# A change to a kernel

A Trainium2 kernel in Tile. Each change is traced through the code before it is run; then its result is given, and at the end why.

## The inputs

From the reference program:

~~~python
D_MODEL = 1024
BATCH = 1
SEQ = 2048
DEPTH = 1
GLA_HEADS = 4
GLA_DK = 64
GLA_DV = 128
GLA_QK_WIDTH = GLA_HEADS * GLA_DK
GLA_WIDTH = GLA_HEADS * GLA_DV
GATE_RANK = 16
GATE_NORMALIZER = 16.0
CHUNK = 64
CONV_WIDTH = D_MODEL // 2
CONV_GROUPS = 8
CONV_K = 3
MIX_WIDTH = GLA_WIDTH + CONV_WIDTH
D_FF = int(math.ceil(8 * D_MODEL / 3 / 256) * 256)
NORM_EPS = 1e-6
COL_Q = GLA_QK_WIDTH
COL_K = GLA_QK_WIDTH
COL_V = GLA_WIDTH
COL_G = GLA_WIDTH
COL_A = GATE_RANK
COL_CB = CONV_WIDTH
COL_CC = CONV_WIDTH
COL_CH = CONV_WIDTH
IN_COLS = COL_Q + COL_K + COL_V + COL_G + COL_A + COL_CB + COL_CC + COL_CH
kernel_name = "hymba_gla_shortconv_block"
_drawn_inputs = setup_inputs
def setup_inputs(seed: int = 0) -> dict:
    key = jax.random.key(seed)
    ks = jax.random.split(key, 16)
    f32 = jnp.float32
    n = lambda k, shape, scale: (jax.random.normal(k, shape, f32) * scale)
    return {
        "x": n(ks[0], (BATCH, SEQ, D_MODEL), 1.0),
        "norm1_g": 1.0 + n(ks[1], (DEPTH, D_MODEL), 0.02),
        "w_in": n(ks[2], (DEPTH, D_MODEL, IN_COLS), D_MODEL ** -0.5),
        "w_gate_up": n(ks[3], (DEPTH, GATE_RANK, GLA_QK_WIDTH), GATE_RANK ** -0.5),
        "b_gate": n(ks[4], (DEPTH, GLA_QK_WIDTH), 0.01),
        "gla_norm_g": 1.0 + n(ks[5], (DEPTH, GLA_DV), 0.02),
        "conv_w": n(ks[6], (DEPTH, CONV_K, CONV_WIDTH), CONV_K ** -0.5),
        "w_out": n(ks[7], (DEPTH, MIX_WIDTH, D_MODEL), MIX_WIDTH ** -0.5),
        "norm2_g": 1.0 + n(ks[8], (DEPTH, D_MODEL), 0.02),
        "w_ffn_gate": n(ks[9], (DEPTH, D_MODEL, D_FF), D_MODEL ** -0.5),
        "w_ffn_up": n(ks[10], (DEPTH, D_MODEL, D_FF), D_MODEL ** -0.5),
        "w_ffn_down": n(ks[11], (DEPTH, D_FF, D_MODEL), D_FF ** -0.5),
        "norm_f_g": 1.0 + n(ks[12], (D_MODEL,), 0.02),
    }
def setup_inputs(seed=0):
    import zlib
    import numpy as np
    out = dict(_drawn_inputs(seed))
    spreads = {}
    factors = {'b_gate': 8.0, 'gla_norm_g': 6.834, 'norm2_g': 4.98, 'norm_f_g': 2.887}
    for name, (base, spread) in spreads.items():
        noise = np.random.default_rng([zlib.crc32(name.encode()), seed]).standard_normal(out[name].shape)
        drawn = base * np.exp(spread * noise) if base else spread * noise
        out[name] = __import__('jax').numpy.asarray(drawn.astype(out[name].dtype))
    for name, factor in factors.items():
        out[name] = (out[name] * factor).astype(out[name].dtype)
    return out
~~~

## The kernel

This version passes the check below. Parts that the changes do not touch are left out, as marked.

~~~python
# ... lines 1 to 5 stand in the diff
from concourse import mybir
from concourse._compat import with_exitstack
from concourse.masks import make_identity
F32 = mybir.dt.float32
F32R = mybir.dt.float32r
U32 = mybir.dt.uint32
I32 = mybir.dt.int32
AF = mybir.ActivationFunctionType
ALU = mybir.AluOpType
PSUM = bass.MemoryType.PSUM
DRAM = bass.MemoryType.DRAM
P = 128
D = 1024
SEQ = 2048
PB = 512
NB = SEQ // PB
KD = D // P
PT = PB // P
HEADS = 4
# ... lines 25 to 27 left out
LAST_GROUP = GROUPS[-1]
EARLY = 7
EPS = 1e-6
PRODUCTS = [
    ("A11", "B11"), ("S1", "T1"), ("S2", "T2"), ("A12", "B21"),
    ("S3", "T3"), ("S4", "B22"), ("A22", "T4"),
# ... lines 34 to 36 left out
C_G1, C_G2, C_GF, C_BG, C_GN, C_CW = 0, 8, 16, 24, 26, 27
N_SMALL = 39
@with_exitstack
def tile_hymba_block(ctx, tc, x, xt, win, wa, wgu, wout, wffn, wdown, wdown_first, small, out):
    nc = tc.nc
    act, dve, pool, pe = nc.scalar, nc.vector, nc.gpsimd, nc.tensor
    def pool_of(name, bufs, **kw):
        return ctx.enter_context(tc.tile_pool(name=name, bufs=bufs, **kw))
    const = pool_of("const", 1)
    opp = pool_of("opp", 28)
    rawp = pool_of("rawp", 2)
    wqp = pool_of("wqp", 4)
    tp = pool_of("tp", 9)
    tiny = pool_of("tiny", 2)
# ... lines 51 to 53 left out
    mixer = mixing.enter_context(tc.tile_pool(name="mixer", bufs=1))
    mtiny = mixing.enter_context(tc.tile_pool(name="mtiny", bufs=2))
    bx = [mixing.enter_context(tc.tile_pool(name="bx", bufs=11)), None]
    ident = const.tile([P, P], F32, name="ident")
    make_identity(nc, ident)
    ones = const.tile([P, P], F32, name="ones")
# ... lines 60 to 76 left out
    carry = mixer.tile([P, HEADS, P], F32, name="carry")
# ... lines 78 to 86 left out
    s_kq, s_d, s_v, s_g = scratch("sk", 4), scratch("sd", 2), scratch("sv", 4), scratch("sg", 4)
# ... lines 88 to 90 left out
    s_act = [
        [
            {
                n: made_ahead(f"sa{half}_{m}_{n}", n)
                for n in ("B11", "B12", "B21", "B22", "T1", "T2", "T3", "T4")
# ... lines 96 to 98 left out
        for half in range(2)
    ]
    s_h2 = {n: [dram.tile([P, PB], F32, name=f"sf{n}_{k}") for k in range(4)] for n in LATER}
    s_h2p = {
        n: [made_ahead(f"sh{n}_{k}", n) for k in range(4)] for _, n in PRODUCTS
    }
    s_h1 = {
        n: [made_ahead(f"si{n}_{k}", n) for k in range(4)] for _, n in PRODUCTS
    }
    def col(c):
        return sml[:, c : c + 1]
    def bank(name="mm"):
        return ps.tile([P, PB], F32, name=name, tag="mm")
    def tt(name):
        return tp.tile([P, PB], F32, name=name, tag="t")
    def bt(name, shape=(P, PB)):
        return bx[0].tile(list(shape), F32, name=name, tag="b")
    def load(dst, src):
        return nc.sync.dma_start(dst, src)
    def store(dst, src):
# ... lines 119 to 132 stand in the diff
    def rsqrt(y, v, l, y0):
        act.activation(l, v, AF.Ln)
        e = act.activation(y0, l, AF.Exp, scale=-0.5)
        newton(y, v, l, y0)
        return e
    def newton(y, v, l, y0):
        dve.tensor_tensor(l, y0, y0, ALU.mult)
        dve.scalar_tensor_tensor(l, l, -0.5, v, ALU.mult, ALU.mult)
        dve.scalar_tensor_tensor(y, l, 1.5, y0, ALU.add, ALU.mult)
    def column_rstd(ssq, n, rb=None):
        rb = ssq if rb is None else rb
        tot = bank("tot")
        pe.matmul(tot[:], ones[:], ssq[:], start=True, stop=True)
        finish_rstd(rb, tot, n)
        return rb
    def position_rstd(n, *sums, into=()):
        s, rb = bank("rs"), bank("rb_ps")
        tot, v, l = [s[:, i * PT : (i + 1) * PT] for i in range(3)]
        y = tiny.tile([P, PT], F32, name="py", tag="py")[:]
        for t in range(PT):
            for i, ssq in enumerate(sums):
# ... lines 154 to 157 left out
        dve.tensor_scalar(v, tot, 1.0 / n, EPS, ALU.mult, ALU.add)
        rsqrt_by_exponent(v, l, y)
        rep = bt("rep", (P, PT, P))
# ... lines 161 to 163 left out
        for dst in (rb, *into):
# ... lines 165 to 167 left out
    def rsqrt_by_exponent(v, l, y):
        li = l.bitcast(I32)
        dve.tensor_scalar(li, v.bitcast(I32), 1, None, ALU.arith_shift_right)
        dve.tensor_scalar(y.bitcast(I32), li, -1, 0x5F3759DF, ALU.mult, ALU.add)
        for _ in range(3):
            dve.tensor_tensor(l, v, y, ALU.mult)
            dve.scalar_tensor_tensor(l, l, -0.5, y, ALU.mult, ALU.mult)
            dve.scalar_tensor_tensor(y, l, 1.5, y, ALU.add, ALU.mult)
    last_rep = []
    def finish_rstd(v, tot, n, rb=None):
        l, y0 = bt("l"), bt("y0")
# ... lines 179 to 191 left out
    def tick():
        pace[0] += 1
        if pace[0] % 2 == 0 or hurry:
            step()
        elif ahead and pace[0] % 4 == 1:
            next(ahead[0], None)
    def in_turn(one, *others):
        for other in others:
            for _ in other:
                yield
                if next(one, True) is None:
                    yield
        yield from one
# ... lines 205 to 207 left out
    def pause(n):
        for _ in range(n):
            yield
# ... lines 211 to 217 left out
    def no_operands():
        return {b: [] for _, b in PRODUCTS}
    def combine(src, g, rb, put):
        order = [kj for k in range(4) for kj in ((k, 0), (k, 1), (k + 4, 1), (k + 4, 0))]
        ahead = deque()
        def fetch():
            if order:
                k, j = order.pop(0)
                h = bt("h")
                load(h[:], src(k, j))
                ahead.append((k, j, h))
        def quad():
            k, j, h = ahead.popleft()
            fetch()
            return scaled(col(g + k), rb[j], h)
        fetch()
        fetch()
        for k in range(4):
            b11 = quad()
            put("B11", k, b11)
            yield
            b12, t1 = quad(), bt("t1")
            pool.tensor_tensor(t1[:], b12[:], b11[:], ALU.subtract)
            put("T1", k, t1)
            yield
            b22 = quad()
            pool.tensor_tensor(t1[:], b22[:], t1[:], ALU.subtract)
            put("T2", k, t1)
            yield
            pool.tensor_tensor(b12[:], b22[:], b12[:], ALU.subtract)
            put("T3", k, b12)
            yield
            b21 = quad()
            put("B21", k, b21)
            yield
            pool.tensor_tensor(t1[:], b21[:], t1[:], ALU.subtract)
            put("T4", k, t1)
# ... lines 255 to 331 stand in the diff
        if halves:
            h = halves.pop()
        else:
            h = wqp.tile([P, 2, PB], F32R, name="wq", tag="wq")
            if n == PB // 2:
                halves.append(h[:, :, n:])
            h = h[:, :, 0:n]
        split(src, h[:, 0, :], h[:, 1, :])
        return h
    def raw_weights(src):
        n = src.shape[-1]
        raw = rawp.tile([P, 4 * PB], F32, name="raw", tag="raw")[:, 0 : 4 * n]
# ... lines 344 to 351 stand in the diff
        w = {"A11": weight_quarter(a11)}
        pool.tensor_tensor(s1, a21, a22, ALU.add)
# ... lines 354 to 365 stand in the diff
        n = len(op)
        c = slice(k * P, (k + 1) * P)
        wh, wl = w[:, 0, c], w[:, 1, c]
        xh, xl = op[k][:, 0, :], op[k][:, 1, :]
# ... lines 370 to 377 stand in the diff
                split(y[:], o[:, 0, :], o[:, 1, :])
        unsplit.clear()
        def mul(i, o=None):
            first = o is None
            o = bank() if first else o
            n, m = PRODUCTS[i]
            for k in range(len(ops[m])):
                product_step(o, w[n], ops[m], k, first)
            tick()
            return o
        def plus(t, o):
            dve.tensor_tensor(t[:], o[:], t[:], ALU.add)
            return t
        def copied(name, o, at):
            if onto is not None:
                return plus(onto[at], o)
            t = tt(name) if into is None else into[at]
            last_out[:] = [act.activation(t[:], o[:], AF.Copy)]
            return t
        oa = mul(0)
        c11 = copied("c11", oa, (0, 0))
        ob = mul(1)
        c22 = copied("c22", ob, (1, 1))
        mul(2, oa)
        c12 = copied("c12", oa, (0, 1))
        plus(c11, mul(3))
        mul(4, oa)
        plus(c22, oa)
        mul(5, ob)
        plus(c12, ob)
        mul(6, oa)
        if into is not None or onto is not None:
            copied("c21", oa, (1, 0))
        return [(0, 0, c11, False), (1, 1, c22, False), (0, 1, c12, False), (1, 0, oa, True)]
    def settled(c, in_psum):
        if not in_psum:
            return c
        s = tt("c11")
        act.activation(s[:], c[:], AF.Copy)
        return s
    last_silu = []
    def silu(c, in_psum):
        s = tt("sg") if in_psum else c
        last_silu[:] = [act.activation(s[:], c[:], AF.Silu)]
        return s
    def row_stats(b):
        ssq = mtiny.tile([P, PT, 2], F32, name="ssq", tag="ssq")
        def fetch(t):
            xs = [bt("xn") for _ in range(2)]
            for e, xn in enumerate(xs):
                r0 = b * PB + t * P
                load(xn[:], x[r0 : r0 + P, e * PB : (e + 1) * PB])
            return xs
        nxt = fetch(0)
        yield
        for t in range(PT):
            xs = nxt
            if t + 1 < PT:
                nxt = fetch(t + 1)
            with behind(last_out or unit_splits):
                for e, xn in enumerate(xs):
                    act.activation(xn[:], xn[:], AF.Square, accum_out=ssq[:, t, e : e + 1])
# ... lines 440 to 513 stand in the diff
        load(raw[:], wa)
# ... lines 515 to 533 stand in the diff
                store(s_h1[n][k][:], h[:])
                return
            hi, lo = [bx[0].tile([P, PB], F32R, name=e, tag="b") for e in ("hi", "lo")]
            split(h[:], hi[:], lo[:])
# ... lines 538 to 544 stand in the diff
        ops = no_operands()
        for _, n in PRODUCTS:
            ops[n] = [(load_whole if n in WHOLE else load_pair)(p) for p in src[n]]
        return ops
    def load_whole(src):
        o = opp.tile([P, 2, PB], F32R, name="op", tag="op")
        load(o[:, 1, :].bitcast(F32), src[:])
        split(o[:, 1, :].bitcast(F32), o[:, 0, :], o[:, 1, :])
        return o
    def load_pair(src):
        o = opp.tile([P, 2, PB], F32R, name="op", tag="op")
        load(o[:].bitcast(F32), src[:])
        return o
    def second_factor():
        low = slice(64, 96)
        factor = carry.rearrange("p h c -> p (h c)")
        with tc.issue_after(last_hi[0].ins):
            act.activation(wgu_sb[:], factor[0:96, 0:256], AF.Copy)
        dve.tensor_tensor(
            wgu_sb[low, :], factor[low, 0:256], wgu_sb[low, :].bitcast(F32), ALU.subtract
        )
        dve.memset(carry[:], 0.0)
    def gate(half, ops):
        a = bank("a_ps")
        names = "B11", "T1", "B21", "B22"
        for n in names:
            for k in range(4):
                q = {"B11": 3 * k + 1, "T1": 3 * k, "B21": 2 * k + 13, "B22": 2 * k + 12}[n]
                w = wa_sb[:, 32 * q : 32 * q + P]
                for e in range(2):
                    pe.matmul(
                        a[:], w, ops[n][k][:, e, :], start=(n, k, e) == ("B11", 0, 0),
                        stop=n == "B22" and k == 3 and e == 1, skip_group_check=True,
                    )
        stacks = []
        if half == 0:
            second_factor()
        for j in range(2):
            stack = bx[0].tile([96, PB], F32R, name="a_sb", tag="b")
            r, low = [slice(32 * n, 32 * n + 32) for n in (j, 1 - j)]
            act.activation(stack[r, :], a[r, :], AF.Copy)
            act.activation(stack[64:96, :], a[r, :], AF.Copy)
            dve.tensor_tensor(stack[low, :], a[r, :], stack[r, :].bitcast(F32), ALU.subtract)
            stacks.append(stack)
        yield
        for j in range(2):
            small = decays[2 * half + j] = [
                mtiny.tile([P, 2, PT], F32, name=n, tag=n, bufs=4) for n in ("em", "dn", "el")
            ]
            for i in range(2):
                z = bank("z")
                pe.matmul(
                    z[:], wgu_sb[:, i * P : (i + 1) * P], stacks[j][:], start=True, stop=True
                )
                forget_gate(2 * half + j, i, z, *small)
                yield
    def forget_gate(b, i, z, em, dn, el):
        bg = col(C_BG + i)
        t1, t2 = bt("g1"), bt("g2")
        act.activation(t1[:], z[:], AF.Abs, bias=bg)
        dve.tensor_scalar(t2[:], z[:], bg, 0.0, ALU.add, ALU.min)
        act.activation(t1[:], t1[:], AF.Exp, scale=-1.0)
        act.activation(t1[:], t1[:], AF.Ln, bias=one_t)
        dve.tensor_tensor(t2[:], t2[:], t1[:], ALU.subtract)
        for t in range(PT):
            s = slice(t * P, (t + 1) * P)
            dve.tensor_tensor_scan(t1[:, s], ones[:], t2[:, s], 0.0, ALU.mult, ALU.add)
        bs = t1.rearrange("p (a b) -> p a b", b=P)
        dd = t2.rearrange("p (a b) -> p a b", b=P)
        act.activation(em[:, i, :], bs[:, :, 63], AF.Exp, scale=1.0 / 16.0)
        dve.tensor_tensor(dd, bs, bs[:, :, 63:64].to_broadcast([P, PT, P]), ALU.subtract)
# ... lines 616 to 637 stand in the diff
            for r, j, c, p in next(units):
                store(s_g[2 * half + j][i0 + r][:], silu(c, p)[:])
        background.append(gla_half(half))
        for i0 in (0, 2):
            cc = {(r, j): settled(c, p) for r, j, c, p in next(units)}
            ch = {(r, j): c for r, j, c, _ in next(units)}
            for r in range(2):
                i = i0 + r
                left = halo[:, i, :]
                for j in range(2):
                    s = tp.tile([P, PB + 2], F32, name="u", tag="t")
                    dve.tensor_tensor(s[:, 2:], ch[r, j][:], cc[r, j][:], ALU.mult)
                    act.activation(s[:, 0:2], left, AF.Copy)
                    left = s[:, PB : PB + 2]
                    y = cc[r, j]
                    act.activation(y[:], s[:, 0:PB], AF.Copy, scale=col(C_CW + i))
                    for n in (1, 2):
                        dve.scalar_tensor_tensor(
                            y[:], s[:, n : n + PB], col(C_CW + 4 * n + i), y[:], ALU.mult, ALU.add
                        )
                if half == 0:
                    act.activation(halo[:, i, :], left, AF.Copy)
            for r, j, c, _ in next(units):
                y = cc[r, j]
                dve.tensor_tensor(y[:], c[:], y[:], ALU.mult)
                hi = tp.tile([P, PB], F32R, name="hi", tag="t")
                split(y[:], hi[:], y[:].bitcast(F32R))
                dst = s_mix[2 * half + j][i0 + r]
                store(dst[:, 0, :], hi[:].bitcast(F32))
                store(dst[:, 1, :], y[:])
    def gla_half(half):
        chunks = [(b, t) for b in (2 * half, 2 * half + 1) for t in range(PT)]
        with tc.issue_after(last_silu[0].ins):
            tables = act.preload_act_table_set("natural_log_exp_and_others")
# ... lines 672 to 689 left out
    done = set()
# ... lines 691 to 693 left out
        for dst, src in ((kq, s_kq[b]), (e[:, 2:4, :], s_d[b]), (vt, s_v[b]), (g, s_g[b])):
# ... lines 695 to 726 left out
    def gla_outputs(b, t, kq, kt, v, g):
        first = b == 0 and t == 0
        _, dn, el = decays[b]
# ... lines 730 to 734 left out
        if b < NB - 1 or t < PT - 1:
# ... lines 736 to 742 left out
            for i in range(2):
                last = el[:, i, t : t + 1]
# ... lines 745 to 752 left out
        ssq, l, y0 = [mtiny.tile([P, HEADS], F32, name=n, tag=n) for n in ("hsq", "hl", "hy")]
# ... lines 754 to 771 left out
        raw = rawp.tile([P, 4, PB], F32, name="raw", tag="raw")
# ... lines 773 to 788 left out
    def out_proj(half, ops, ahead=None, rest=None):
        ssq = []
# ... lines 791 to 828 left out
        for _ in range(6):
            yield
        rb = []
# ... lines 832 to 850 left out
        for _ in range(4):
# ... lines 852 to 865 left out
        rb = []
# ... lines 867 to 877 left out
        ops, loads = no_operands(), raw_loads[-2]
        for _, n in PRODUCTS:
# ... lines 880 to 914 left out
    def ffn_down(half):
# ... lines 916 to 918 left out
        for u, m0 in enumerate(GROUPS):
# ... lines 920 to 935 left out
            for d0 in range(0, KD, 2):
                src = wdown[4 * u - 4 + d0 // 2] if u else wdown_first[d0 // 2]
# ... lines 938 to 957 left out
                onto = {(r, j): y[d0 + r, j] for r in range(2) for j in range(2)}
                unit(src, ops, onto=onto, raw=None if d0 else raw)
                for r, j in ((0, 0), (1, 1), (0, 1), (1, 0)):
                    yy = onto[r, j]
# ... lines 962 to 970 left out
    def finish_later(half):
        for j in range(2):
            ssq = tiny.tile([P, PB], F32, name="ssx0", tag="ssx0", bufs=1)
# ... lines 974 to 979 left out
            rb = position_rstd(D, ssq)
# ... lines 981 to 986 left out
    def last_unit(src, ops, b12, y, ssq):
        raw = raw_weights(src)
        w = [weight_quarter(raw[:, i, :]) for i in (0, 1, 3, 2)]
        columns = (ops["B11"], ops["B21"]), (b12, ops["B22"])
        def gain(d, j):
# ... lines 992 to 999 left out
        def factors(j):
            v, y0 = [tiny.tile([P, PT], F32, name="py", tag="py") for _ in range(2)]
# ... lines 1002 to 1004 left out
            rep = bt("rep", (P, PT, P))
# ... lines 1006 to 1008 left out
        def spread(j, rep):
            rb = bank("rb_ps")
            for t in range(PT):
                turned = pe.transpose(rb[:, t * P : (t + 1) * P], rep[:, t, :], ident[:])
            act.activation(ssq[j][:], rb[:], AF.Copy)
            return rb, turned
        def scale(j, d, rb):
            eng, by = (dve, rb) if rb is not None else (pool, ssq[j])
# ... lines 1017 to 1021 left out
        with tc.issue_after(gained.ins):
            tables = act.preload_act_table_set("natural_log_exp_and_others")
        q = {}
        for j in range(2):
            for r in range(2):
                o = bank()
                for i in range(2):
                    with ExitStack() as stack:
                        if j or r or i:
                            stack.enter_context(tc.issue_after(done.ins))
                        if j and r and i:
                            rb, done = spread(0, rep)
                            add_up(1, ssq[1], True)
                            stack.enter_context(tc.issue_after(done.ins))
                        for k in range(len(b12)):
                            done = product_step(o, w[2 * r + i], columns[j][i], k, i == 0)
                if j and r:
                    for d in (2, 5, 6):
                        scale(0, d, None)
                    for d in (0, 1, 3):
                        scale(0, d, rb)
                yy = y[KD - 2 + r, j]
                added = dve.tensor_tensor(yy, o[:], yy, ALU.add)
                q[j] = tt("q")
                with tc.issue_after(tables.ins):
                    act.activation(q[j][:], yy, AF.Square)
                gain(KD - 2 + r, j)
                if not r:
                    pool.tensor_tensor(ssq[j][:], ssq[j][:], q[j][:], ALU.add)
                if j and not r:
                    add_up(0, ssq[0], True)
                    add_up(0, q[0], False)
                    rep = factors(0)
        for d in (4, 7):
            with tc.issue_after(added.ins):
                scale(0, d, rb)
        add_up(1, q[1], False)
        rep = factors(1)
        rb1, _ = spread(1, rep)
# ... lines 1061 to 1079 stand in the diff
    in_proj(1, ops)
    drain_background(lambda: (1, PT - 1) in done)
    ssq = out_proj(0, build_mix(0))
    drain_background(lambda: (3, PT - 1) in done)
    h2 = no_operands()
    ssq = out_proj(1, build_mix(1), h2_first(ssq, h2), h2_rest(h2))
    ahead.append(h2_ahead(ssq))
    mixing.close()
    bx[:] = [
        ctx.enter_context(tc.tile_pool(name=n, bufs=bufs, reuse_waits="tile"))
        for n, bufs in (("fx", 11), ("fo", 3))
    ]
    for half in range(2):
        ffn_up(half, load_h2() if half else h2)
        ffn_down(half)
    drain_background()
    for _ in ahead[0]:
        pass
_INS = ["x", "xt", "win", "wa", "wgu", "wout", "wffn", "wdown", "wdown_first", "small"]
_OUTS = [((NB, P, KD, PB), "float32")]
def _layout(i):
    import numpy as np
# ... lines 1102 to 1108 left out
    def unit(m, c0, c1):
        t0, t1 = tiles(m, c0), tiles(m, c1)
        quads = [t0[:4], t0[4:], t1[4:], t1[:4]]
        return np.stack(quads).transpose(2, 0, 1, 3).reshape(P, 4, PB)
    win = [unit(w, s, s + P) for s in (k, q, v, v + 256, g, g + 256)]
# ... lines 1114 to 1117 left out
    wgu = np.zeros((4, 32, 256), w.dtype)
# ... lines 1119 to 1128 left out
    def down(m0, n):
        us = []
# ... lines 1131 to 1156 left out
def kernel(**inputs):
# ... lines 1158 to 1165 left out
    for name in _INS:
        a = given[name]
        arrays[f"in_{name}_dram"] = a
        args.append(
            nc.dram_tensor(
# ... lines 1171 to 1173 left out
    for i, (shape, dtype) in enumerate(_OUTS):
        dt = _mybir.dt.from_np(_np.dtype(dtype))
        args.append(nc.dram_tensor(f"out_{i}_dram", shape, dt, kind="ExternalOutput").ap())
# ... lines 1177 to 1181 left out
~~~

## The check

Each version is built for the chip and then run in the instruction-level simulator with its race detector on. The run must end, and the outputs must be finite and agree with the reference within bounds. A version can fail by a data race, a semaphore race, a deadlock, NaN or inf, wrong values, a read of memory that it has not written, or a refusal by the build. The simulator fills memory that was never written with NaN and refuses most reads of bytes that still belong to an earlier tile. Tile gives a tile its slot at its first write; tiles of one tag take their slots in the order in which the code first writes them, while other ready work may be reordered; a deadlock over slots is found when the kernel is built. The race detector takes semaphore waits and drains, with what follows from them, as order. Queue order serves between TensorE's matmuls and transposes, except in the row-tile case below; on another engine it does not order a compute instruction's write after an earlier compute instruction's read, whatever the distance. It also counts as data races, when nothing orders them, two engines on one PSUM bank and 32-partition quadrant, reads included; two matmuls from different row tiles of one tiling mode into one bank and quadrant; and two Pool instructions in which different Q7 cores both read or both write the same 16 partitions, the cores being counted from each operand's start partition. A wait on an engine's compute instruction covers its earlier compute instructions. Most reads of SBUF or PSUM bytes last written under another tensor's name are refused, padding included.

## Change 1, to the kernel above

~~~diff
--- before.py
+++ after.py
@@ -1,5 +1,6 @@
 from contextlib import ExitStack, contextmanager
 from collections import deque
+from functools import partial
 from itertools import chain
 import concourse.bass as bass
 import concourse.tile as tile
@@ -119,14 +120,35 @@
         return nc.sync.dma_start(dst, src)
     last_hi, last_lo, raw_loads = [], [], []
     last_out = []
-    second_weights, unit_splits, unsplit = [], [], []
+    unit_splits, unsplit = [], []
     @contextmanager
     def behind(marks):
         with ExitStack() as stack:
             for m in marks:
                 stack.enter_context(tc.issue_after(m.ins))
             yield
+    tails, late, ordered = {}, [], []
+    def queued(eng, issue):
+        with behind([tails[eng]] if eng in tails else []):
+            tails[eng] = issue()
+        return tails[eng]
+    def catch_up():
+        while late:
+            last_lo[:] = [queued(dve, late.pop(0))]
+    def split_in_order(src, hi, lo, gain=None):
+        scale = 1.0 if gain is None else gain
+        last_hi[:] = [queued(act, lambda: act.activation(hi, src, AF.Copy, scale=scale))]
+        catch_up()
+        top = hi.bitcast(F32)
+        if gain is None:
+            late.append(lambda: dve.tensor_tensor(lo, src, top, ALU.subtract))
+        else:
+            late.append(
+                lambda: dve.scalar_tensor_tensor(lo, src, gain, top, ALU.mult, ALU.subtract)
+            )
     def split(src, hi, lo):
+        if ordered:
+            return split_in_order(src, hi, lo)
         last_hi[:] = [act.activation(hi, src, AF.Copy)]
         last_lo[:] = [dve.tensor_tensor(lo, src, hi.bitcast(F32), ALU.subtract)]
         return last_lo[0]
@@ -255,77 +277,6 @@
             yield
             put("B22", k, b22)
             yield
-    def build_first(quad, w):
-        ops = {b: [] for _, b in PRODUCTS}
-        h, o = {}, {}
-        quarters = ("A11", "A12"), ("A21", "A22")
-        los = []
-        def weight(n, i, *marks):
-            with ExitStack() as stack:
-                for m in (last_exp[0], *marks):
-                    stack.enter_context(tc.issue_after(m.ins))
-                w[n] = weight_quarter(first_raw[0][:, i, :])
-        weight("A11", 0, last_copy[0])
-        los.append(last_lo[0])
-        for j in range(2):
-            for r in range(2):
-                o[r, j] = bank()
-            for k in range(KD):
-                with tc.issue_after(los[-2 if len(los) > 2 else -1].ins):
-                    h[k, j] = quad(k, j)
-                if (j, k) == (0, 0):
-                    weight("A21", 3, last_scaled[0])
-                x = opp.tile([P, 2, PB], F32R, name="op", tag="op")
-                los.append(split(h[k, j][:], x[:, 0, :], x[:, 1, :]))
-                hi = last_hi[0]
-                if j == 0 and k in (1, 2):
-                    weight(*(("A12", 1), ("A22", 2))[k - 1], los[-1])
-                if j == 0 and k < PT:
-                    with tc.issue_after(hi.ins):
-                        row_squares(k)
-                if (j, k) == (0, PT + 2):
-                    rbs[1] = rows_rstd(squares[1][:, :, 0])
-                name = ("B11", "B12")[j] if k < 4 else ("B21", "B22")[j]
-                ops.setdefault(name, []).append(x)
-                c = slice(k % 4 * P, (k % 4 + 1) * P)
-                for r in range(2):
-                    q = w[quarters[r][k // 4]]
-                    with tc.issue_after(last_turn[0].ins):
-                        pe.matmul(o[r, j][:], q[:, 0, c], x[:, 0, :], start=k == 0, stop=False)
-                    pe.matmul(o[r, j][:], q[:, 1, c], x[:, 0, :], start=False, stop=False)
-                    pe.matmul(o[r, j][:], q[:, 0, c], x[:, 1, :], start=False, stop=k == KD - 1)
-        def differences(wanted):
-            for n, y, a, b in (
-                ("T1", (0, 0), (0, 1), (0, 0)), ("T2", (0, 0), (4, 1), (0, 0)),
-                ("T3", (0, 1), (4, 1), (0, 1)), ("T4", (0, 0), (4, 0), (0, 0)),
-            ):
-                for k in range(4 if n in wanted else 0):
-                    yy, aa, bb = [h[k + dk, j] for dk, j in (y, a, b)]
-                    with tc.issue_after(los[-1].ins):
-                        dve.tensor_tensor(yy[:], aa[:], bb[:], ALU.subtract)
-                    o = opp.tile([P, 2, PB], F32R, name="op", tag="op")
-                    ops[n].append(o)
-                    if n == "T4":
-                        unsplit.append((yy, o))
-                    else:
-                        with behind(second_weights):
-                            split(yy[:], o[:, 0, :], o[:, 1, :])
-        return ops, [(r, j, o[r, j], True) for j in range(2) for r in range(2)], differences
-    def plain_unit(src, ops, differences):
-        raw = raw_weights(src)
-        us, columns = [], (("B11", "B21"), ("B12", "B22"))
-        w = [weight_quarter(raw[:, i, :]) for i in (0, 1, 3, 2)]
-        second_weights[:] = last_hi + last_lo
-        differences(("T1", "T2", "T3"))
-        for r in range(2):
-            for j in range(2):
-                o = bank()
-                for i, n in enumerate(columns[j]):
-                    for k in range(4):
-                        product_step(o, w[2 * r + i], ops[n], k, i == 0)
-                    tick()
-                us.append((r, j, settled(o, True), False))
-        return us
     halves = []
     def weight_quarter(src):
         n = src.shape[-1]
@@ -344,8 +295,12 @@
         raw = raw.rearrange("p (a n) -> p a n", a=4)
         raw_loads.append(load(raw, src))
         return raw
-    def unit_weights(src, raw=None):
+    def unit_weights(src, raw=None, between=()):
         raw = raw_weights(src) if raw is None else raw
+        between = iter(between)
+        def others():
+            for job in next(between, ()):
+                job()
         n = src.shape[-1]
         a11, a12, a22, a21 = [raw[:, i, :] for i in range(4)]
         s1 = rawp.tile([P, PB], F32, name="s1", tag="s1", bufs=1)[:, 0:n]
@@ -354,12 +309,18 @@
         pool.tensor_tensor(a21, a11, a21, ALU.subtract)
         pool.tensor_tensor(a11, s1, a11, ALU.subtract)
         w["S1"] = weight_quarter(s1)
+        others()
         w["S2"] = weight_quarter(a11)
+        others()
         w["A12"] = weight_quarter(a12)
+        others()
         w["S3"] = weight_quarter(a21)
+        others()
         pool.tensor_tensor(a12, a12, a11, ALU.subtract)
         w["S4"] = weight_quarter(a12)
+        others()
         w["A22"] = weight_quarter(a22)
+        others()
         halves.clear()
         return w
     def product_step(o, w, op, k, first):
@@ -370,8 +331,11 @@
         pe.matmul(o[:], wh, xh, start=first and k == 0, stop=False, skip_group_check=True)
         pe.matmul(o[:], wh, xl, start=False, stop=False, skip_group_check=True)
         return pe.matmul(o[:], wl, xh, start=False, stop=k == n - 1, skip_group_check=True)
-    def unit(src, ops, into=None, onto=None, raw=None):
-        w = unit_weights(src, raw)
+    def unit(src, ops, into=None, onto=None, raw=None, between=()):
+        w = unit_weights(src, raw, between)
+        if ordered:
+            catch_up()
+            ordered.clear()
         unit_splits[:] = last_hi + last_lo
         with behind(unit_splits):
             for y, o in unsplit:
@@ -440,74 +404,248 @@
             yield
         dve.tensor_tensor(ssq[:, :, 0], ssq[:, :, 0], ssq[:, :, 1], ALU.add)
         squares[b] = ssq
-    def rows_rstd(ssq, tables=True):
-        v, l, y0 = [mtiny.tile([P, PT], F32, name=n, tag=n) for n in ("msq", "rl", "ry")]
+    def rows_rstd(ssq):
+        v, l, y = [mtiny.tile([P, PT], F32, name=n, tag=n) for n in ("msq", "rl", "ry")]
         dve.tensor_scalar(v[:], ssq, 1.0 / D, EPS, ALU.mult, ALU.add)
-        if tables:
-            last_exp[:] = [rsqrt(v[:], v[:], l[:], y0[:])]
-        else:
-            rsqrt_by_exponent(v[:], l[:], y0[:])
-            v = y0
+        rsqrt_by_exponent(v[:], l[:], y[:])
         rb_ps, rep = bank("rb_ps"), bt("rep", (P, PT, P))
         for t in range(PT):
-            last_copy[:] = [
-                dve.tensor_copy(rep[:, t, :], v[:, t : t + 1].to_broadcast([P, P]))
-            ]
-            last_turn[:] = [
-                pe.transpose(rb_ps[:, t * P : (t + 1) * P], rep[:, t, :], ident[:])
-            ]
+            dve.tensor_copy(rep[:, t, :], y[:, t : t + 1].to_broadcast([P, P]))
+            pe.transpose(rb_ps[:, t * P : (t + 1) * P], rep[:, t, :], ident[:])
         return rb_ps
-    rbs, raws, first_weights, last_load, rows, squares = {}, {}, {}, [], {}, {}
-    last_scaled, last_turn = [], []
-    first_raw, last_exp, last_copy = [], [], []
-    def row_squares(t):
-        act.activation(rows[t], rows[t], AF.Square, accum_out=squares[1][:, t, 0:1])
-    def first_loads():
-        raw = rawp.tile([P, 4, PB], F32, name="raw", tag="raw")
-        first_raw[:] = [raw]
-        xrs = {}
-        for b in range(2):
-            squares[b] = mtiny.tile([P, PT, 2], F32, name="ssq", tag="ssq")
+    rbs, squares = {}, {}
+    def opening():
+        w_raw = rawp.tile([P, 4, PB], F32, name="raw", tag="raw")
+        h, raw_op, rows, w = {}, {}, {}, {}
+        for j in range(2):
+            for k in range(KD):
+                if j:
+                    h[k, j] = bt("h")
+                elif k < 4:
+                    h[k, j] = tiny.tile(
+                        [P, PB], F32, name="h", tag=("ssx0", "ssx1", "rb", "rb")[k],
+                        bufs=1 if k < 2 else 2,
+                    )
+                else:
+                    h[k, j] = tt("h")
+        def fetch_x(k, j):
+            load(h[k, j][:], xt[j, :, k, :])
+        def fetch_w(i):
+            load(w_raw[:, i, :], win[0][:, i, :])
+        def fetch_rows(b, t):
+            rows[b, t] = opp.tile([P, 2 * PB], F32, name="xr", tag="op")
+            r0 = b * PB + t * P
+            load(rows[b, t][:], x[r0 : r0 + P, :])
+        warm = bank("warm")
+        for _ in range(12):
+            pe.matmul(warm[:, 0:P], ones[:], ones[:], start=True, stop=True)
+        fetch_w(0)
+        fetch_x(0, 0)
+        fetch_w(3)
+        for k in (1, 2, 3):
+            fetch_x(k, 0)
+        fetch_w(1)
+        fetch_x(4, 0)
+        fetch_w(2)
+        fetch_x(5, 0)
+        for t in (0, 1):
+            fetch_rows(0, t)
+        for k in (6, 7):
+            fetch_x(k, 0)
+        for t in (2, 3):
+            fetch_rows(0, t)
+        for k in range(KD):
+            fetch_x(k, 1)
+        raw = raw_weights(win[1])
+        for t in range(PT):
+            fetch_rows(1, t)
+        raw2 = raw_weights(win[2])
+        for i in range(6):
+            load(
+                carry[16 * i : 16 * i + 16, 0:2, :],
+                wgu[0:16, :].rearrange("p (h c) -> p h c", c=P),
+            )
+        ordered.append(True)
+        def weight(n, src):
+            w[n] = wqp.tile([P, 2, PB], F32R, name="wq", tag="wq")
+            split(src, w[n][:, 0, :], w[n][:, 1, :])
+        def operand(k, j):
+            x = raw_op[k, j] = opp.tile([P, 2, PB], F32R, name="op", tag="op")
+            split_in_order(h[k, j][:], x[:, 0, :], x[:, 1, :], col(C_G1 + k))
+        def square(b, t):
+            if b not in squares:
+                squares[b] = mtiny.tile([P, PT, 2], F32, name="ssq", tag="ssq")
+            r = rows[b, t][:]
+            queued(
+                act,
+                lambda: act.activation(
+                    r, r, AF.Square, accum_out=squares[b][:, t, 0:1]
+                ),
+            )
+        def first_estimate(b):
+            v, l, y = [mtiny.tile([P, PT], F32, name=n, tag=n) for n in ("msq", "rl", "ry")]
+            ssq = squares[b][:, :, 0]
+            queued(
+                dve, lambda: dve.tensor_scalar(v[:], ssq, 1.0 / D, EPS, ALU.mult, ALU.add)
+            )
+            queued(act, lambda: act.activation(l[:], v[:], AF.Ln))
+            queued(act, lambda: act.activation(y[:], l[:], AF.Exp, scale=-0.5))
+            return v, l, y
+        def spread(v, l, y):
+            for f in (
+                lambda: dve.tensor_tensor(l[:], y[:], y[:], ALU.mult),
+                lambda: dve.scalar_tensor_tensor(l[:], l[:], -0.5, v[:], ALU.mult, ALU.mult),
+                lambda: dve.scalar_tensor_tensor(v[:], l[:], 1.5, y[:], ALU.add, ALU.mult),
+            ):
+                queued(dve, f)
+            rep = bt("rep", (P, PT, P))
             for t in range(PT):
-                xrs[b, t] = opp.tile([P, 2 * PB], F32, name="xr", tag="op")
-                rows[t] = xrs[b, t][:]
-        for c in range(2):
-            for t in range(PT):
-                f = slice(c * PB, (c + 1) * PB)
-                load(xrs[0, t][:, f], x[t * P : (t + 1) * P, f])
-        for i in (0, 3, 1, 2):
-            raw_loads.append(load(raw[:, i, :], win[0][:, i, :]))
-        for t in range(PT):
-            load(xrs[1, t][:], x[PB + t * P : PB + (t + 1) * P, :])
+                queued(
+                    dve,
+                    lambda: dve.tensor_copy(
+                        rep[:, t, :], v[:, t : t + 1].to_broadcast([P, P])
+                    ),
+                )
+            return rep
+        def turn(rep, mark):
+            rb = bank("rb_ps")
+            with behind([mark]):
+                for t in range(PT):
+                    done = pe.transpose(rb[:, t * P : (t + 1) * P], rep[:, t, :], ident[:])
+            return rb, done
+        def keep(b, rb):
+            rbs[b] = bt("rb")
+            queued(act, lambda: act.activation(rbs[b][:], rb[:], AF.Copy))
+        def normed(k, j):
+            y = h[k, j][:]
+            queued(
+                dve,
+                lambda: dve.scalar_tensor_tensor(
+                    y, y, col(C_G1 + k), rbs[j][:], ALU.mult, ALU.mult
+                ),
+            )
+        def out(o, dst, j):
+            c = tt("c")
+            queued(dve, lambda: dve.tensor_tensor(c[:], o[:], rbs[j][:], ALU.mult))
+            store(dst[:], c[:])
+        def difference(y, a, b):
+            queued(dve, lambda: dve.tensor_tensor(y[:], a[:], b[:], ALU.subtract))
+        ops = no_operands()
+        def final(n, k, y):
+            o = opp.tile([P, 2, PB], F32R, name="op", tag="op")
+            ops[n].append(o)
+            split(y[:], o[:, 0, :], o[:, 1, :])
+        def made(n):
+            for k in range(4):
+                b11, b12, b21, b22 = h[k, 0], h[k, 1], h[k + 4, 0], h[k + 4, 1]
+                y, a, b = {
+                    "B11": (b11, None, None), "B21": (b21, None, None), "B22": (b22, None, None),
+                    "T1": (b11, b12, b11), "T2": (b11, b22, b11), "T3": (b12, b22, b12),
+                    "T4": (b11, b21, b11),
+                }[n]
+                if a is not None:
+                    difference(y, a, b)
+                final(n, k, y)
+        o = {(u, r, j): None for u in range(2) for j in range(2) for r in range(2)}
+        def step3(acc, q, k, x, first, last):
+            c = slice(k % 4 * P, (k % 4 + 1) * P)
+            pe.matmul(acc[:], q[:, 0, c], x[:, 0, :], start=first, stop=False)
+            pe.matmul(acc[:], q[:, 1, c], x[:, 0, :], start=False, stop=False)
+            return pe.matmul(acc[:], q[:, 0, c], x[:, 1, :], start=False, stop=last)
+        def column(k, j):
+            for r in range(2):
+                if k == 0:
+                    o[0, r, j] = bank()
+                q = w[(("A11", "A12"), ("A21", "A22"))[r][k // 4]]
+                last = step3(o[0, r, j], q, k, raw_op[k, j], k == 0, k == KD - 1)
+            return last
+        weight("A11", w_raw[:, 0, :])
+        operand(0, 0)
+        weight("A21", w_raw[:, 3, :])
+        for k in (1, 2, 3):
+            operand(k, 0)
+        weight("A12", w_raw[:, 1, :])
+        operand(4, 0)
+        weight("A22", w_raw[:, 2, :])
+        operand(5, 0)
+        square(0, 0)
+        square(0, 1)
+        operand(6, 0)
+        operand(7, 0)
+        square(0, 2)
+        square(0, 3)
         for k in range(KD):
-            raws[1, k] = bt("h")
-            last_load[:] = [load(raws[1, k][:], xt[1, :, k, :])]
-        q2 = opp.tile([P, 2, PB], F32, name="q", tag="op")
-        for c in range(2):
-            for k in range(4 * c, 4 * c + 4):
-                raws[0, k] = bank("xt")
-            for t in range(PT):
-                xr = xrs[0, t][:, c * PB : (c + 1) * PB]
-                act.activation(
-                    q2[:, t % 2, :], xr, AF.Square, accum_out=squares[0][:, t, c : c + 1]
-                )
-                for k in range(4):
-                    pe.transpose(
-                        raws[0, 4 * c + k][:, t * P : (t + 1) * P], xr[:, k * P : (k + 1) * P],
-                        ident[:],
-                    )
+            column(k, 0)
+        operand(0, 1)
+        est = first_estimate(0)
+        operand(1, 1)
+        operand(2, 1)
+        rep = spread(*est)
+        for k in range(3):
+            mark = column(k, 1)
+        rb, turned = turn(rep, mark)
+        operand(3, 1)
+        keep(0, rb)
+        operand(4, 1)
+        operand(5, 1)
+        normed(0, 0)
+        operand(6, 1)
+        normed(1, 0)
+        operand(7, 1)
+        with behind([turned]):
+            for k in range(3, KD):
+                column(k, 1)
+        normed(2, 0)
+        out(o[0, 0, 0], s_kq[0][0], 0)
+        normed(3, 0)
+        out(o[0, 1, 0], s_kq[0][1], 0)
+        for n, i in (("A11", 0), ("A21", 3)):
+            weight(n, raw[:, i, :])
+        made("B11")
+        square(1, 0)
+        square(1, 1)
+        for n, i in (("A12", 1), ("A22", 2)):
+            weight(n, raw[:, i, :])
+        square(1, 2)
+        square(1, 3)
+        for k in range(4, KD):
+            normed(k, 0)
+        est = first_estimate(1)
+        catch_up()
+        rep = spread(*est)
+        def second(j, i):
+            for r in range(2):
+                if i == 0:
+                    o[1, r, j] = bank()
+                q = w[(("A11", "A12"), ("A21", "A22"))[r][i]]
+                for k in range(4 * i, 4 * i + 4):
+                    last = step3(o[1, r, j], q, k, raw_op[k, j], k == 0, k == KD - 1)
+            return last
+        rb, turned = turn(rep, second(0, 0))
+        keep(1, rb)
+        with behind([turned]):
+            for j, i in ((0, 1), (1, 0), (1, 1)):
+                second(j, i)
         for k in range(4):
-            h = tt("h")
-            dve.tensor_copy(h[:], raws[0, k][:])
-            raws[0, k] = h
-        ssq = squares[0]
-        dve.tensor_tensor(ssq[:, :, 0], ssq[:, :, 0], ssq[:, :, 1], ALU.add)
-        rbs[0] = rows_rstd(ssq[:, :, 0])
-        rbs["copy"] = bt("rb")
-        act.activation(rbs["copy"][:], rbs[0][:], AF.Copy)
+            normed(k, 1)
+        for r in range(2):
+            out(o[0, r, 1], s_kq[1][r], 1)
+        for k in range(4, KD):
+            normed(k, 1)
+        made("T1")
+        between = [
+            [partial(made, "T2")],
+            [partial(out, o[1, r, 0], s_kq[0][2 + r], 0) for r in range(2)],
+            [partial(made, "B21")],
+            [partial(out, o[1, r, 1], s_kq[1][2 + r], 1) for r in range(2)]
+            + [partial(made, "T3")],
+            [partial(made, "B22")],
+            [partial(made, "T4")],
+        ]
+        return ops, raw2, between
     def scaled(g, rb, h, into=None):
         y = h if into is None else into
-        last_scaled[:] = [dve.scalar_tensor_tensor(y[:], h[:], g, rb[:], ALU.mult, ALU.mult)]
+        dve.scalar_tensor_tensor(y[:], h[:], g, rb[:], ALU.mult, ALU.mult)
         return y
     def gate_weights():
         raw = bt("wa", (P, KD, 32))
@@ -515,19 +653,11 @@
         top = wa_sb[:, 0 : 12 * 32].rearrange("p (k e c) -> p k e c", e=6, c=16)
         low = wa_sb[:, 12 * 32 : 20 * 32].rearrange("p (k e c) -> p k e c", e=4, c=16)
         r0, r1 = raw[:, 0:4, 0:16], raw[:, 4:8, 0:16]
-        with behind(second_weights):
+        with behind(unit_splits):
             split(r0, top[:, :, 2, :], top[:, :, 3, :])
             split(r0, top[:, :, 4, :], top[:, :, 5, :])
             split(r1, low[:, :, 2, :], low[:, :, 3, :])
         yield
-    def build_h():
-        def quad(k, j):
-            in_psum = j == 0 and k >= 4
-            return scaled(
-                col(C_G1 + k), rbs["copy" if in_psum else j], raws[j, k],
-                tt("h") if in_psum else None,
-            )
-        return build_first(quad, first_weights)
     def h1_ahead():
         def put(n, k, h):
             if n in WHOLE:
@@ -538,7 +668,7 @@
             for e, y in enumerate((hi, lo)):
                 store(s_h1[n][k][:, e, :], y[:].bitcast(F32))
         for b in (2, 3):
-            rbs[b] = rows_rstd(squares[b][:, :, 0], tables=False)
+            rbs[b] = rows_rstd(squares[b][:, :, 0])
             yield
         yield from combine(lambda k, j: xt[2 + j, :, k, :], C_G1, (rbs[2], rbs[3]), put)
     def load_pairs(src):
@@ -616,22 +746,16 @@
         act.activation(el[:, i, :], dd[:, :, P - 1], AF.Exp, scale=1.0 / 16.0)
         dve.tensor_tensor(dn[:, i, :], em[:, i, :], el[:, i, :], ALU.mult)
         store(s_d[b][i][:], t2[:])
-    def in_proj(half, ops, first=None, differences=None):
+    def in_proj(half, ops, raw=None, between=()):
         def units():
-            for u in range(12):
-                with ExitStack() as stack:
-                    if half == 0 and u == 1:
-                        stack.enter_context(tc.issue_after(last_load[0].ins))
-                    if half or u > 1:
-                        us = unit(win[u], ops)
-                    else:
-                        us = plain_unit(win[u], ops, differences) if u else first
-                if half == 0 and u == 1:
-                    del ops["B12"]
-                    differences(("T4",))
-                yield us
+            if half == 0:
+                yield unit(win[2], ops, raw=raw, between=between)
+            for u in range(0 if half else 3, 12):
+                yield unit(win[u], ops)
         units = units()
         for dst, i0 in ((s_kq, 0), (s_kq, 2), (s_v, 0), (s_v, 2)):
+            if half == 0 and dst is s_kq:
+                continue
             for r, j, c, p in next(units):
                 store(dst[2 * half + j][i0 + r][:], settled(c, p)[:])
         for i0 in (0, 2):
@@ -1061,19 +1185,16 @@
         for d in range(KD):
             scale(1, d, None if d in (2, 5) else rb1)
     act.preload_act_table_set("natural_log_exp_and_others")
-    first_loads()
-    for i in range(6):
-        load(carry[16 * i : 16 * i + 16, 0:2, :], wgu[0:16, :].rearrange("p (h c) -> p h c", c=P))
-    ops, first, differences = build_h()
+    ops, raw, between = opening()
     hurry.append(True)
     background.extend(
         [
-            gate_weights(), pause(8), in_turn(gate(0, ops), row_stats(2), row_stats(3)),
+            pause(1), gate_weights(), pause(5), in_turn(gate(0, ops), row_stats(2), row_stats(3)),
             unhurried(),
             h1_ahead(),
         ]
     )
-    in_proj(0, ops, first, differences)
+    in_proj(0, ops, raw, between)
     drain_background(lambda: len(background) < 2)
     ops = load_pairs(s_h1)
     background.append(gate(1, ops))
~~~

### Trace

1. The hunks, in order.
- Import of `partial`.
- `second_weights` goes. `tails`, `late`, `ordered`, `queued`, `catch_up` and `split_in_order` arrive, and `split` diverts to the last of these while `ordered` is set.
- `build_first` and `plain_unit` go.
- `unit_weights` and `unit` take `between` jobs. `unit` calls `catch_up()` and clears `ordered`.
- `rows_rstd` keeps only the exponent path.
- `first_loads` becomes `opening`. It touches tags "raw", "op" (28 slots), "wq" (4), "t" (9), "b" (11), the tiny tags "ssx0", "ssx1" and "rb", and the "mm" banks.
- `scaled` and `gate_weights` drop their old marks. `build_h` goes.
- `in_proj` starts half 0 at `win[2]`, because `s_kq` for half 0 is stored by `opening` and by the `between` jobs that it returns.
- The driver calls `opening()` and changes the pauses.

2. `queued`. It wraps one instruction in `tc.issue_after` of the engine's previous queued one and records it in `tails`. `issue()` is called at once, so lambdas capturing `t`, `k` or `y` see the current values. Late binding does no harm in `spread`, `normed` or `difference`. `queued` itself does not call `catch_up`.

3. `split_in_order`. The order inside one call is: queue the `hi` activation, run `catch_up()` (which emits subtractions left by earlier calls), then `late.append(...)` its own subtraction. After every call exactly one low half is therefore not yet traced. Its variables are locals of that call, so the closure keeps the right tiles. Question: does every reader of a low half get traced after a later `split` or `catch_up`?

4. First trips. `weight("A11", ...)` emits hi(A11), and late = [lo A11]. `operand(0, 0)` emits hi(x00) and lo(A11), and late = [lo x00]. `weight("A21", ...)` emits its hi and lo(x00). `operand(1, 0)` emits lo(A21), and so on. `operand(4, 0)` emits lo(A12), and `operand(5, 0)` emits lo(A22). All four weight quarters are complete before any column.

5. Last trips before the first columns. `square(0, 0)` and `square(0, 1)` queue only ACT Square instructions, and late = [lo x50]. `operand(6, 0)` emits lo(x50). `operand(7, 0)` emits hi(x70) and lo(x60), and late = [lo x70]. `square(0, 2)` and `square(0, 3)` go through `queued(act, ...)` and emit nothing on DVE. Then comes `for k in range(KD): column(k, 0)`.

6. The columns by hand. For k = 0, the operand `raw_op[0, 0]` has both halves traced. Its bank is taken by `o[0, r, 0] = bank()`, and `start=True` falls on the first of the three matmuls. For k = 4, the quarter is `w["A12"]` or `w["A22"]`, with both halves present. For k = 7, `step3` issues `pe.matmul(acc[:], q[:, 0, c], x[:, 1, :], ...)` on `raw_op[7, 0]`. The only writer of `x[:, 1, :]` is the closure still in `late`. The next `catch_up()` is inside `operand(0, 1)`, which the code reaches only after all eight columns.

7. Can scheduling rescue that read? Dependencies come from the traced order. The later-traced DVE subtraction is a write after this read, so it is held behind the matmul. No edge makes the matmul wait for it, and if one did exist it would run the wrong way.

8. What do the bytes hold? Tag "op" has 28 slots. First writes before this point are the eight "xr" tiles and the eight operands x00 to x70, at most 16 tiles. Each tile is 2 * 512 * 4 = 4096 bytes per partition, and for x70 only the first 2048 are written. If its slot is fresh, the other 2048 bytes were never written by anyone. If the slot is reused from a squared row, they belong to the earlier tile. Either state makes the read improper.

9. Is the pattern repeated? `operand(2, 1)` leaves lo(x21) in `late`. `spread(*est)` uses `queued(dve, ...)` without `catch_up`. `column(2, 1)` then reads `raw_op[2, 1][:, 1, :]`, the same fault again. By contrast, `operand(7, 1)` precedes `column(7, 1)` with only `normed(1, 0)` and other columns between, so that low half is missing as well. Three operands are affected.

10. The second unit. Its weights A11, A21, A12 and A22 come through `weight`. After `est = first_estimate(1)` stands an explicit `catch_up()`, so lo(A22) is traced before `second(0, 0)`. That place is closed, and it shows what steps 6 and 9 lack.

11. `between` jobs. `made("T4")` leaves one subtraction pending after `others()`. `unit` runs `catch_up()` before `mul(0)`, so the weights and operands are complete by the first product there. `ordered.clear()` follows, and later splits are immediate.

12. Slots. Tag "b" holds eight `h[k, 1]`, plus `rep` and `rbs[0]`, then a second `rep` after the first is turned, and `rbs[1]`: 8 + 2 + 1 = 11. Tag "raw" has two slots and three users. The load of `raw2` waits for the splits of `w_raw`, whose inputs were loaded earlier on the sync queue, so no cycle appears. Tag "t" holds four `h` and short-lived `c` tiles within 9.

13. New operands. `scalar_tensor_tensor(lo, src, gain, top, ...)` reads SBUF only. `out` reads one PSUM tensor and one SBUF tensor on DVE, within the limit of one PSUM tensor input that the Trainium skill's PSUM page gives. `square` accumulates into `squares[b][:, t, 0:1]`, and only column 0 is read by `first_estimate`. Each of these is legal.

14. Weighing. The read in `column(7, 0)` precedes its only writer in the trace on every schedule, and it comes ahead of the two repeats. Should the simulator only propagate the fill, it would surface as NaN in `o[0, r, 0]`. The direct description is a read of bytes not yet written. The forecast is that the run stops on that matmul's moving operand.

Verdict before the run: it reads memory that it has not written, or goes out of bounds (chance of passing: 4 in 100).

### Result

The version read memory that it had not written, or went out of bounds.

~~~text
RuntimeError: Attempt to read data for sbuf tensor op_579 (id: 57) accessed memory that's uninitialized
~~~

## Trying a fix

Step 6 finds it: the uninitialized operand tile, here `op_579` (id 57), is most likely `raw_op[7, 0]`; step 9 lists the repeats. A `catch_up()` in `column` serves all three. The same deferral lets `unit_weights` overwrite `a11` before A11's low half reads it, so that place needs one too.

~~~diff
--- before.py
+++ after.py
@@ -306,4 +306,5 @@
         s1 = rawp.tile([P, PB], F32, name="s1", tag="s1", bufs=1)[:, 0:n]
         w = {"A11": weight_quarter(a11)}
+        catch_up()
         pool.tensor_tensor(s1, a21, a22, ALU.add)
         pool.tensor_tensor(a21, a11, a21, ALU.subtract)
@@ -554,4 +555,5 @@
             return pe.matmul(acc[:], q[:, 0, c], x[:, 1, :], start=False, stop=last)
         def column(k, j):
+            catch_up()
             for r in range(2):
                 if k == 0:
~~~

Every column now follows its operand's low half in the trace, and A11's subtraction precedes the Pool write of `a11`, which would otherwise give wrong values. No tile is added. The moved subtractions need only their own high half and earlier Vector work, so a new cycle is unlikely. The build already accepted the slots. What remains is a later fault hidden by this early stop, in the races or the left-out lines. Chance of passing: 80 in 100.

The patched version passed the check.

The run confirms that the patched version passes the check; it was not run on a chip. It bears out both hunks together. That lo(A11) alone would have failed rests on the code, since no run tested that hunk by itself. The patch cures the fault and keeps the queue chains and the `between` jobs, giving up the deferral only of x70, x21, x71 and the lo(A11) of `unit_weights`. The printed code shows no other place to mend.

## Why change 1 failed

The rule is that Tile takes dependencies from the traced order: a writer traced after a reader becomes a write that waits for that read. It comes from the code's tracing under Tile, and the runs bear it out. Before the change `split` traced both halves in one call, so no operand or weight left it with a half missing.

The same rule, the other way round, governs the second fault. A deferred reader traced after its source has been overwritten takes the new value. In `unit_weights` lo(A11) would have been formed from `a11` as rewritten by `pool.tensor_tensor(a11, s1, a11, ALU.subtract)`, giving finite wrong weights. The old `split` traced that subtraction before the Pool line.

A chip would be harmed by the first fault: by the code the matmul takes stale SBUF bytes as the low half.

The trace in hindsight. The forecast was right, by the right cause. Steps 5 to 7 decided it, and step 8's counts of 16 tiles and 4096 bytes and step 9's three operands hold against the code.

Step 9 is false in "with only `normed(1, 0)` and other columns between": `normed(1, 0)` precedes `operand(7, 1)`, and no flush follows before the columns.

Step 11's "so the weights and operands are complete" holds only in that every half has been traced by then. It misses the second fault: the lo(A11) of `unit_weights` is traced after Pool has overwritten `a11`, so its value is wrong.

The repeats named in step 9 are absent from the patched version. The failing run settles step 8's doubt: fresh bytes, not another tile's.

To carry over. When a change defers the write of one half of a tile to a later call, check at each reader that the last deferred write has been traced, and check that nothing overwrites its source, as Pool does with `a11`, before it is.
